# A change to a kernel

A Trainium2 kernel in raw Bass. Each change is traced through the code before it is run; then its result is given, and at the end why.

## The inputs

From the reference program:

~~~python
D_MODEL = 1024
BATCH = 1
SEQ = 512
DEPTH = 1
GRID_W = 64
CTX_LEN = 256
EPS = 1e-6
NA_HEADS = 8
HEAD_DIM = 64
NA_WIDTH = NA_HEADS * HEAD_DIM
NA_ROWS = 8
NA_COLS = 16
ROPE_THETA = 10000.0
SSD_HEADS = 8
SSD_HEAD_DIM = 64
SSD_WIDTH = SSD_HEADS * SSD_HEAD_DIM
SSD_GROUPS = 2
SSD_STATE = 128
SSD_CONV = 3
SSD_CHUNK = 128
GN = SSD_GROUPS * SSD_STATE
XBC_WIDTH = SSD_WIDTH + 2 * GN
MIX_WIDTH = NA_WIDTH + SSD_WIDTH
IN_WIDTH = 3 * NA_WIDTH + SSD_WIDTH + XBC_WIDTH + 2 * SSD_HEADS
D_FF = 2816
FFN_CONV = 3
DEPTH_2 = 2
N_META = 16
ATT_BLOCK = 128
ATT_HEADS = 16
ATT_HEAD_DIM = 64
DN_HEADS = 8
DN_HEAD_DIM = 128
DN_CONV = 4
DN_CHUNK = 64
FFN_DIM = 2816
N_ATTN_LAYERS = (DEPTH_2 + 1) // 2
N_DN_LAYERS = DEPTH_2 // 2
ATT_HD = ATT_HEADS * ATT_HEAD_DIM
DN_HD = DN_HEADS * DN_HEAD_DIM
ATT_IN = 4 * ATT_HD + ATT_HEADS
DN_IN = 4 * DN_HD + 2 * DN_HEADS
NEG = -1e30
_drawn_inputs = setup_inputs
def setup_inputs(seed=0):
    out = dict(first_inputs(seed))
    for name, value in second_inputs(seed + 1).items():
        if name != "x":
            out[name + "_2"] = value
    return out
def setup_inputs(seed=0):
    import zlib
    import numpy as np
    out = dict(_drawn_inputs(seed))
    spreads = {}
    factors = {'rpb': 3.511, 'ssd_conv_b': 7.49, 'ssd_d': 4.266, 'ffn_conv_b': 8.0}
    for name, (base, spread) in spreads.items():
        noise = np.random.default_rng([zlib.crc32(name.encode()), seed]).standard_normal(out[name].shape)
        drawn = base * np.exp(spread * noise) if base else spread * noise
        out[name] = __import__('jax').numpy.asarray(drawn.astype(out[name].dtype))
    for name, factor in factors.items():
        out[name] = (out[name] * factor).astype(out[name].dtype)
    return out
~~~

## The kernel

This version passes the check below. Parts that the changes do not touch are left out, as marked.

~~~python
from collections import deque, namedtuple
from contextlib import ExitStack
import numpy as np
import concourse.bass as bass
from concourse import mybir
F = mybir.dt.float32
R = mybir.dt.float32r
ALU = mybir.AluOpType
ACT = mybir.ActivationFunctionType
AX = mybir.AxisListType
D = 1024
KD = D // 128
S = 512
CT = 256
NM = 16
L = S + NM
EPS = 1e-6
FF = 2816
NF = FF // 128
GROUPS = [(0, 8), (8, 8), (16, 6)]
TILES = [(0, NM)] + [(NM + 128 * i, 128) for i in range(4)]
HALF = [(0, L // 2), (L // 2, L // 2)]
# ... lines 23 to 52 left out
class Signals:
    def __init__(self, handles):
        self.handles = handles
# ... lines 56 to 58 left out
    def mark(self, sem, *event):
        self.count[sem] += 1
        self.value[(sem, *event)] = self.count[sem]
    def at(self, sem, *event):
        return self.value[(sem, *event)]
    def up(self, sem, *event):
        self.sent[sem] += 1
        assert self.value[(sem, *event)] >= self.sent[sem], (sem, event)
        return self.handles[sem]
# ... lines 68 to 70 left out
    def up(self):
        self.n += 1
        return self.sem
# ... lines 74 to 76 left out
    def wait_ge(self, sem, value):
        if self.met.get(sem.name, 0) < value:
            self.eng.wait_ge(sem, value)
            self.met[sem.name] = value
Panel = namedtuple("Panel", "stage m kc spans w k0 c0 group")
SEMS = (
# ... lines 83 to 89 left out
def program(nc, io):
    ctx = ExitStack()
    with ctx:
        handles = {n: ctx.enter_context(nc.semaphore(n)) for n in SEMS}
        sig = Signals(handles)
        at, up = sig.at, sig.up
# ... lines 96 to 98 left out
        def sbt(stack, name, shape, dt=F):
            return stack.enter_context(nc.sbuf_tensor("t_" + name, shape, dt))
        ps = [ctx.enter_context(nc.psum_tensor(f"ps{i}", [128, 512], F)) for i in range(8)]
        MUL, ADD, SUB = ALU.mult, ALU.add, ALU.subtract
# ... lines 103 to 110 left out
        def put(kind, *ix, banks=0, of=4):
# ... lines 112 to 114 left out
            for name in SIGNALS.get(kind, "").split():
                sem, _, tag = name.partition("/")
                sig.mark(sem, kind, *ix, *([tag] if tag else []))
        def bank(*item):
            return banks_at[item]
# ... lines 120 to 129 left out
        roots = [sbt(ctx, f"roots{i}", [128, 20]) for i in range(4)]
# ... lines 131 to 133 left out
        rstd = sbt(ctx, "rstd", [128, S + CT + 4])
# ... lines 135 to 137 left out
        def col(name, i=0, n=1):
            a = COL[name][0] + i
            return vec[:, a:a + n]
# ... lines 141 to 160 left out
        NEAR, LAST = [(NM - 2, 258), (NM + 256, 256)], [(NM, S)]
# ... lines 162 to 192 left out
        WIDE = [("ao", "up2", "down2"), ("up3", "down3")]
        feed_at = {first_of(x) + i: a for a, x in enumerate(("gate", "up2", "rate", "up3")) for i in range(3)}
        FED = set(feed_at)
        slot_of, slot_free, turns = [], [], deque([0, 1])
        for j, p in enumerate(panels):
            wide = next((4 + 2 * i for i, stages in enumerate(WIDE) if p.stage in stages), None)
# ... lines 199 to 250 left out
        def flush(before=1 << 30, now=1 << 30, spare=0):
# ... lines 252 to 285 left out
        def taken(j, then, ended=False, keep=1):
# ... lines 287 to 294 left out
            for sem in read_by(j):
                sig.mark(sem, "take", j)
# ... lines 297 to 360 left out
        norms, squares = [], []
        sqb_turn, sqb_last = [0], [None, None]
        def square_sum(n, acc, src, ready, adders, hold=(), last=KD - 1):
            squares.append((n, acc, src, ready, adders, hold, last))
            return len(squares) - 1
        def halves_of(n):
            return [slice(0, n // 2), slice(n // 2, n)]
# ... lines 368 to 373 left out
        def put_square(q, c):
            adder, last = squares[q][4](c), squares[q][6]
            put("square", q, c)
            if c == last:
                for h in "01":
                    sig.mark("squared", "square", q, c, h)
                    sig.mark("sq_dve", "square", q, c, h)
                take_sqb(("sq_dve", "square", q, c, "1"), "square", q, c)
                return
            sig.mark("squared", "square", q, c)
            if c:
                sig.mark(adder, "square", q, c)
                take_sqb((adder, "square", q, c), "square", q, c)
        def root_of(n, src, ready, scale, dst, hold=(), sums=True):
            norms.append((n, src, ready, scale, dst, hold, sums))
            return len(norms) - 1
        def put_roots(u):
            put("roots", u, banks=1)
            if norms[u][6]:
                sig.mark("summed", "roots", u)
            sig.mark("rooted", "roots", u)
            sig.mark("inverted", "roots", u)
# ... lines 396 to 401 stand in the diff
                sig.mark("rstd_d", "spread", u)
        def put_busy(q, part, n):
            put("busy", q, part, n, banks=1)
        def norm_tiles(n):
            x = 88 if n == L else 128
            return [(t, x) for t in range(0, n, x)]
        def parts_of(n):
            tiles = list(enumerate(norm_tiles(n)))
            return [tiles] if n <= 512 else [tiles[:3], tiles[3:]]
        def norm_tensor(pe, w, held, free):
            def roots_(u):
                n, src, ready, _, _, _, sums = norms[u]
                if not sums:
                    return
                b, = bank("roots", u)
                held(b)
                by_half = ready[0] == "sq_dve"
                if not by_half:
                    w.wait_ge(handles[ready[0]], at(*ready))
                for j, (t0, tn) in enumerate(norm_tiles(n)):
                    if by_half and t0 in (0, n // 2):
                        w.wait_ge(s.sq_dve, at(*ready, "1" if t0 else "0"))
                    ins = pe.matmul(ps[b][0:tn, j:j + 1], src[:, t0:t0 + tn], C("ones", 128, 1), start=True, stop=True)
                ins.then_inc(up("summed", "roots", u), 1)
                free[b] = [(s.rooted, at("rooted", "roots", u))]
            def spread(u):
                n = norms[u][0]
                w.wait_ge(s.inverted, at("inverted", "roots", u))
                w.wait_ge(s.cst_in, 16)
                x = roots[u % 4]
                for b, some in zip(bank("spread", u), parts_of(n)):
                    held(b)
                    a0 = some[0][1][0]
                    for j, (t0, tn) in some:
# ... lines 436 to 441 stand in the diff
                held(b)
                for _ in range(n):
                    pe.matmul(ps[b][:, 0:256], C("ones"), cst[:, 0:256], start=True, stop=True)
                free[b] = ()
            return {"roots": roots_, "spread": spread, "busy": busy}
        def norm_scalar(ac, w):
            def square(q, c):
                n, acc, src, ready, _, hold, end = squares[q]
                if c == end:
                    i, last = sqb_at["square", q, c]
                    if last:
                        w.wait_ge(handles[last[0]], at(*last))
                    for h, t in enumerate(halves_of(n)):
                        for e in ready(c, h):
                            w.wait_ge(handles[e[0]], at(*e))
                        ac.activation(sqb[i][:, t], src(c)[:, t],
                                      ACT.Square).then_inc(up("squared", "square", q, c, str(h)), 1)
                    return
                for e in ready(c):
                    w.wait_ge(handles[e[0]], at(*e))
                if c == 0:
                    for e in hold:
                        w.wait_ge(handles[e[0]], at(*e))
                    ac.activation(acc, src(c), ACT.Square).then_inc(up("squared", "square", q, c), 1)
                    return
                i, last = sqb_at["square", q, c]
                if last:
                    w.wait_ge(handles[last[0]], at(*last))
                ac.activation(sqb[i][:, 0:n], src(c), ACT.Square).then_inc(up("squared", "square", q, c), 1)
            def roots_(u):
                n, src, ready, scale, _, _, sums = norms[u]
                tile, cols = norm_tiles(n)[0][1], len(norm_tiles(n))
                if sums:
                    w.wait_ge(s.summed, at("summed", "roots", u))
                    src = ps[bank("roots", u)[0]]
                else:
                    w.wait_ge(handles[ready[0]], at(*ready))
                w.wait_ge(s.eps_set, 1)
                if u >= 4:
                    w.wait_ge(s.spread, at("spread", "spread", u - 4))
                ac.activation(roots[u % 4][0:tile, 0:cols], src[0:tile, 0:cols], ACT.Sqrt, scale=scale,
# ... lines 483 to 494 stand in the diff
                n, acc, _, _, adders, _, end = squares[q]
                if c == 0 or adders(c) != name:
                    return
                if c == end:
                    i, _ = sqb_at["square", q, c]
                    w.wait_ge(handles[adders(c - 1)], at(adders(c - 1), "square", q, c - 1))
                    for h, t in enumerate(halves_of(n)):
                        w.wait_ge(s.squared, at("squared", "square", q, c, str(h)))
                        eng.tensor_tensor(acc[:, t], acc[:, t], sqb[i][:, t], ADD).then_inc(up(name, "square", q, c, str(h)), 1)
                    return
                w.wait_ge(s.squared, at("squared", "square", q, c))
                if c > 1:
                    w.wait_ge(handles[adders(c - 1)], at(adders(c - 1), "square", q, c - 1))
                i, _ = sqb_at["square", q, c]
                eng.tensor_tensor(acc, acc, sqb[i][:, 0:n], ADD).then_inc(up(name, "square", q, c), 1)
            return square
        def norm_vector(dv, w):
            def roots_(u):
                n = norms[u][0]
# ... lines 514 to 530 stand in the diff
            def load(r):
                kind, i = stream[r]
                if r >= NRAW:
                    was, k = stream[r - NRAW]
                    if was == "cut":
                        w.wait_ge(handles[low_on[k]], at(low_on[k], "cut", k))
                    else:
                        w.wait_ge(s.mod_part, at("mod_part", "mod", k))
                elif r < 2:
                    w.wait_ge(s.squared, at("squared", "turn_x", 4 + r))
# ... lines 541 to 570 left out
            return cut
        def tensor_mm(pe, w, held, free):
            def mm(j, k, n):
                p, slot = panels[j], slot_of[j]
                high, low = operand[p.stage, p.group] if (p.stage, p.group) in operand else operand[p.stage]
                wt, a = ((wh, high), (wh, low), (wl, high))[n]
                first, last = k == 0 and n == 0, k == p.kc - 1 and n == (1 if j in FED else 2)
                if first:
                    w.wait_ge(s.wh_cut, at("wh_cut", "cut", j))
                    for i in range(len(p.spans)):
# ... lines 581 to 592 stand in the diff
                    ins.then_inc(up("mm_done", j), 1)
                    for i in range(len(p.spans)):
                        free[bank_of(j, i)] = [(handles[e], at(e, "take", j)) for e in read_by(j)]
            return mm
        def evac(j):
            p = panels[j]
            return [(ps[bank_of(j, i)][:, 0:tn], t0, tn) for i, (t0, tn) in enumerate(p.spans)]
        NW = S + CT + 1
        s1 = ExitStack()
# ... lines 602 to 750 left out
        def front_scalar(ac, w):
            def turn_x(i):
                _, n, dst, t0 = comes[i]
                if i < 6:
                    w.wait_ge(slot_in[7 + i], 16)
                    if i >= 2:
                        w.wait_ge(s.squared, at("squared", "turn_x", i - 2))
                    ac.activation(rows_of(raw[i % 2]), xin[i], ACT.Square,
                                  accum_out=ssq[:, i:i + 1]).then_inc(up("squared", "turn_x", i), 1)
# ... lines 760 to 764 left out
            def silu_c():
# ... lines 766 to 769 left out
                ac.activation(cs32[:, :, 1], col("c_ctx", 0, 8), ACT.Silu).then_inc(up("cs_ready", "silu_c"), 1)
# ... lines 771 to 776 left out
            def norm1(c, x):
                a, n, g = (0, S, 0) if x == "x" else (S, CT, 1)
                i, _ = sqb_at["norm1", c, x]
                w.wait_ge(s.normed, at("normed", "norm1", c, x))
                ac.activation(hh[:, c, a:a + n], sqb[i][:, 0:n], ACT.Identity, bias=mod[:, c, g:g + 1],
                              scale=1.0).then_inc(up("hi_set", "norm1", c, x), 1)
            return {"turn_x": turn_x, "silu_c": silu_c, "ada_mm": ada_mm, "norm1": norm1}
        def front_vector(dv, w, st):
# ... lines 785 to 810 left out
            def low1(c, x):
                a, n, g = (0, S, 0) if x == "x" else (S, CT, 1)
                i, _ = sqb_at["norm1", c, x]
# ... lines 814 to 1084 left out
        def first_vector(dv, w, st):
            recip_at = {}
            def rope(i):
                b, = bank("rope", i)
                p = rope_j(i)
                dst = qT[:, i, :] if i < 4 else kT[:, i - 4, 0:S]
# ... lines 1091 to 1195 left out
        STATES = [(d, ORDERS[d][n], n == 0) for n in range(5) for d in range(2)]
# ... lines 1197 to 1293 left out
        def scan_tensor(pe, w, held, free):
# ... lines 1295 to 1329 left out
            def state_(k):
                d, c, _ = STATES[k]
# ... lines 1332 to 1377 left out
        def scan_scalar(ac, w):
            def mix(j):
                b, = bank("mix", j)
                w.wait_ge(s.turned, at("turned", "mix", j))
                for m in range(4):
                    src = ps[b][:, 128 * m:128 * m + 128].rearrange("p (w r) -> p r w", r=8)
                    dst = mh[:, m, 0:S].rearrange("p (r w) -> p r w", w=64)[:, :, 16 * j:16 * j + 16]
# ... lines 1385 to 1416 left out
            def norm2(c):
                i, _ = sqb_at["norm2", c]
                w.wait_ge(s.normed, at("normed", "norm2", c))
                ac.activation(fhh[:, c, :], sqb[i][:, 0:S], ACT.Identity, bias=mod[:, SH2 + c, 0:1],
                              scale=1.0).then_inc(up("hi_set", "norm2", c), 1)
# ... lines 1422 to 1443 left out
        def scan_vector(dv, w, st):
# ... lines 1445 to 1469 left out
            def state_(k):
                d, c, _ = STATES[k]
# ... lines 1472 to 1524 left out
            def yout(u):
# ... lines 1526 to 1536 left out
                dst = zs[:, 2 * g:2 * g + 2, 128 * c:128 * c + 128]
                w.wait_ge(s.scaled, at("scaled", "yout", u, "a1"))
                dv.tensor_tensor(dst, dst, yt[:, :, :], MUL).then_inc(up("scaled", "yout", u, "b"), 1)
            def mixs(m):
# ... lines 1541 to 1545 left out
                if m % 2 == 0:
                    w.wait_ge(s.hi_set, at("hi_set", "mixs", m))
                    w.wait_ge(s.normed, at("normed", "mixs", m))
                    dv.tensor_tensor(ml[:, 4 + m, :], zs[:, m, :], mh[:, 4 + m, :].bitcast(F),
                                     SUB).then_inc(up("lo_dve", "mixs", m), 1)
            def take_gated(j):
# ... lines 1552 to 1555 left out
                if p.stage == "down1":
                    was = wo_j + p.m if p.group == 0 else first_of("down1", p.group - 1) + p.m
                    w.wait_ge(s.took_d, at("took_d", "take", was))
                    w.wait_ge(s.squared, at("squared", "square", SQ_1, p.m, *("1" if p.m == KD - 1 else "")))
                dv.scalar_tensor_tensor(out=xl[p.m], in0=evac(j)[0][0], scalar=mod[:, 16 + n, 0:1], in1=xl[p.m],
                                        op0=MUL, op1=ADD).then_inc(up("took_d", "take", j), 1)
            def gain2():
                w.wait_ge(s.mod_set, at("mod_set", "modset", 23))
                dv.scalar_tensor_tensor(out=gain1[:, 2, :], in0=mod[:, SC2:SC2 + 8, 0], scalar=1.0,
                                        in1=col("norm2_w", 0, 8), op0=ADD, op1=MUL).then_inc(up("scaled", "gain2"), 1)
            def norm2(c):
                i, last = sqb_at["norm2", c]
                w.wait_ge(s.rstd_a, at("rstd_a", "spread", NORM_1))
                w.wait_ge(s.scaled, at("scaled", "gain2"))
                w.wait_ge(s.took_d, at("took_d", "take", wo_j + c))
                w.wait_ge(handles[last[0]], at(*last))
# ... lines 1572 to 1575 left out
                dv.scalar_tensor_tensor(out=fhl[:, c, :], in0=sqb[i][:, 0:S], scalar=mod[:, SH2 + c, 0:1],
                                        in1=fhh[:, c, :].bitcast(F), op0=ADD,
                                        op1=SUB).then_inc(up("lo_dve", "norm2", c), 1)
            def fconv(f):
# ... lines 1580 to 1583 left out
                if f >= 2:
                    w.wait_ge(s.hi_set, at("hi_set", "glu", f - 2))
                    w.wait_ge(s.lo_dve, at("lo_dve", "glu", f - 2))
                dv.tensor_scalar(y, u[:, 0:S], col("fconv_w0", f), col("fconv_b", f), MUL, ADD).then_inc(st.up(), 1)
# ... lines 1588 to 1602 left out
            def glu(f):
# ... lines 1604 to 1607 left out
                dv.tensor_tensor(fl[:, k, :], gy[f % 2][:, :], fh[:, k, :].bitcast(F),
                                 SUB).then_inc(up("lo_dve", "glu", f), 1)
# ... lines 1610 to 1612 left out
        def scan_gpsimd(po, w, st):
            def x1_(c):
# ... lines 1615 to 1621 left out
                ins.then_inc(up("pool_x", "x1", c), 1)
            def state_(k):
                d, c, _ = STATES[k]
# ... lines 1625 to 1630 left out
                po.tensor_tensor(heads(xw[k % 4][:, :]), heads(xtm[:, c, :]), over(wend[:, c, 8:16], 64),
                                 MUL).then_inc(up("pool_x", "state", k), 1)
            def prep(u):
                c, g = divmod(u, 2)
                for d in range(2):
                    x = 2 * (u % 2) + d
                    w.wait_ge(s.exped, at("exped", "prep", u, f"c{d}"))
                    po.tensor_tensor(four(Cs[x][:, :]), four(Cs[x][:, :]),
                                     xbc[:, 6 + g, TOK[c]:TOK[c] + 128].unsqueeze(1).broadcast_to([128, 4, 128]),
                                     MUL).then_inc(up("pool_x", "prep", u, f"c{d}"), 1)
# ... lines 1641 to 1645 left out
            def gp_zero():
                w.wait_ge(s.scaled, at("scaled", "gain2"))
                po.memset(gp[0][:, :], 0.0)
                po.memset(gp[1][:, :], 0.0).then_inc(up("pool_x", "gp_zero"), 1)
            return {"x1": x1_, "state": state_, "prep": prep, "mixs": mixs, "gp_zero": gp_zero}
        xa = [xT[:, c, :] for c in range(KD)]
# ... lines 1652 to 1684 left out
        def ffn_and_slots(n):
            with ExitStack() as sb_:
                high_low = [sbt(sb_, f"{x}{n}", [128, 8, L], R) for x in ("ffh", "ffl")]
                pads = [sbt(sb_, f"ffp{n}{i}", [128, L + 2]) for i in range(2)]
                rows = [sbt(sb_, f"ffy{n}{i}", [128, L]) for i in range(4)]
# ... lines 1690 to 1737 left out
        for stage in ("gate", "pair", "sig"):
# ... lines 1739 to 1747 left out
        for x in THIRD_AT:
            for y, all_ in zip(x, (wh, wl)):
                all_.append(y.rearrange("p a n -> p (a n)")[:, 0:D].rearrange("p (k n) -> p k n", k=KD))
        for x in wide_at[0] + wide_at[1]:
            for y, all_ in zip(x, (wh, wl)):
                all_.append(y)
        rows4 = [[x, y, *(z[:, 0:L] for z in sqb)] for x, y in (tq, ffn[0][2][0:2], cq, ffn[1][2][0:2])]
        AHEAD = [("mix_pre0", hh0, hl0), ("ffn_pre0", hh0, hl0), ("mix_pre1", hh1, hl1), ("ffn_pre1", fhh1, fhl1)]
        POST, PRE, rows_hold = {0: NORM_2}, {}, {}
        FROM = [0, 0, 0, 0, NM]
        SEEN = [slice(0, L), slice(NM, L)]
        def on_pool(q, c):
# ... lines 1760 to 1767 stand in the diff
        def feed_of(a):
            def feed(what, c):
# ... lines 1770 to 1775 stand in the diff
                        put("rows", a, 0, banks=2)
                    put("rowsq", a, c)
                elif what == "low":
                    put("low", a, c)
                elif c == 2:
                    put("rows", a, 1)
                    banks_at["rows", a, 1] = bank("rows", a, 0)
                    sig.mark("copied", "rows", a)
                    sqb_last[:] = [("summed", "rows", a, 1)] * 2
                elif c == 4:
                    PRE[a] = root_of(L, ssum, ("copied", "rows", a), 1.0 / D, rstd,
                                     [("step_x", "x", a, KD - 1, "a") if a else ("step_x", "x", a, KD - 1)])
# ... lines 1788 to 1795 left out
        def post_sums(q, stage, group):
            j0 = first_of(stage, group)
            n = square_sum(L - FROM[q], ssum[:, 0:L - FROM[q]], lambda m: STEPS[q][0][m][:, FROM[q]:L],
                           lambda m, h=1: take_by_half(j0 + m, h),
                           lambda m: "sq_dve" if m == KD - 1 else "sq_pool")
            POST[q] = (n, stage)
            return lambda j, m: put_square(n, m)
        def post_root(q):
            POST[q] = root_of(L - FROM[q], ssum, ("sq_dve", "square", POST[q][0], KD - 1), 1.0 / D, rstd)
            last = q == 4
            if not last:
                put_busy(POST[q], 0, 4)
            put_roots(POST[q])
            if not last:
                put_busy(POST[q], 1, 1)
            put_spread(POST[q])
# ... lines 1812 to 1818 stand in the diff
            up_, down = f"up{n + 2}", f"down{n + 2}"
            if n == 0:
                put("ffn_zero", n)
            def then_up(j, m):
                f = GROUPS[panels[j].group][0] + m // 2
                put(f"uconv{m % 2}", n, f)
            for g in range(3):
                gemm((up_,), then_up, feed=None if g else feed_of(a), group=g)
                gemm((down,), post_sums(q, down, 2) if g == 2 else None, tail=g == 2, group=g, two=True)
            flush()
            post_root(q)
            ready_at[up_] = lambda p, k: [("lo_dve", "low", a, k)]
# ... lines 1831 to 1833 left out
        ASPLIT = [(0, 0, 16), (1, 0, 144), (2, 0, 272), (3, 0, 400), (4, 0, 400), (4, 400, 128)]
        BSPLIT = [(0, 0, 264), (0, 264, 264), (1, 128, 400), (2, 256, 272), (3, 384, 144), (4, 512, 16)]
        SIGNALS.update({
            "log_gates": "turned scaled sp_in/0 sp_out/0", "gates_log": "sp_in/1 sp_out/1", "gates_end": "sp_done",
            "cumulated": "turned copied/0 copied/1 scaled", "split_c": "turned hi_set copied lo_dve",
            "att_consts": "hi_set lo_dve", "pair_sq": "squared", "sig_act": "act_fn",
# ... lines 1840 to 1947 left out
        def then_qkv(j, m):
# ... lines 1949 to 1953 left out
            rest = [lambda i=i: tap(h, x, i) for i in (1, 2, 3)] + [lambda: silu_of(h, x)]
# ... lines 1955 to 2093 left out
        def forget_tensor(pe, w, held, free):
# ... lines 2095 to 2133 left out
            def row_max(p, i):
                n, a, wide = ASPLIT[i]
# ... lines 2136 to 2157 left out
            def turn_max(p):
                bs = bank("turn_max", p)
                w.wait_ge(s.maxed, at("maxed", "row_max", p, 5))
                for b, some in zip(bs, (TILES[0:3], TILES[3:5])):
                    held(b)
                    for t0, tn in some:
                        a0 = some[0][0]
# ... lines 2165 to 2168 left out
            def weights(p, i):
                k, q0, wide = BSPLIT[i]
# ... lines 2171 to 2186 left out
            def mixing(p, half):
                bo, bs_ = bank("mixing", p, half)
                q0, wide = HALF[half]
# ... lines 2190 to 2209 left out
        def roots_scalar(ac, w, u, src, w_, scale):
            x, full, rest = roots[u % 4], w_ * (L // 128), L % 128
# ... lines 2212 to 2215 left out
        def forget_scalar(ac, w):
# ... lines 2217 to 2242 left out
            def pair_sq(p, m):
# ... lines 2244 to 2247 left out
                ac.activation(tq[m][:, :], (aq, ak)[m][p % 3][:, :],
                              ACT.Square).then_inc(up("squared", "pair_sq", p, m), 1)
# ... lines 2250 to 2254 left out
            def sig_act(p):
                d = aog[p % 2][:, :]
                w.wait_ge(s.took_d, at("took_d", "take", first_of("sig", p)))
# ... lines 2258 to 2273 left out
            def weights(p, i):
                k, q0, wide = BSPLIT[i]
# ... lines 2276 to 2302 left out
        def roots_vector(dv, w, u, w_):
            x, full, rest = roots[u % 4], w_ * (L // 128), L % 128
            dv.reciprocal(x[:, 0:full], x[:, 0:full])
            return dv.reciprocal(x[0:rest, full:full + w_], x[0:rest, full:full + w_])
        def scaled_by_rstd(dv, w, j, a, part_=slice(0, 128)):
# ... lines 2308 to 2311 left out
        def forget_vector(dv, w, st):
            def take_gate(j):
                w.wait_ge(s.rstd_a, at("rstd_a", "spread", PRE[0]))
                w.wait_ge(s.rstd_d, at("rstd_d", "spread", PRE[0]))
# ... lines 2316 to 2335 left out
            def att_consts():
                w.wait_ge(s.rstd_a, at("rstd_a", "spread", NORM_2))
# ... lines 2338 to 2342 left out
                dv.tensor_copy(sel[:, :], inv[:, 0:16]).then_inc(up("lo_dve", "att_consts"), 1)
            def split_c():
# ... lines 2345 to 2347 left out
                dv.tensor_tensor(c2[96:112, :], cT[:, :], c2[0:16, :].bitcast(F),
                                 SUB).then_inc(up("lo_dve", "split_c"), 1)
# ... lines 2350 to 2362 left out
            def pair_norm(p, m):
# ... lines 2364 to 2367 left out
                w.wait_ge(s.lo_dve, at("lo_dve", "att_consts"))
                dv.scalar_tensor_tensor(out=d, in0=d, scalar=col("k_norm") if m else qn8[:, :], in1=tq[m][:, :], op0=MUL,
                                        op1=MUL).then_inc(up("normed", "pair_norm", p, m), 1)
            def row_max(p, i):
                n, _, wide = ASPLIT[i]
# ... lines 2373 to 2385 left out
            def mixing(p, half):
                bo, bs_ = bank("mixing", p, half)
                q0, wide = HALF[half]
# ... lines 2389 to 2391 left out
                dv.reciprocal(inv[:, :], ps[bs_][:, 0:wide]).then_inc(up("inverted", "mixing", p, half), 1)
# ... lines 2393 to 2404 left out
            def take_down(j):
# ... lines 2406 to 2412 left out
                w.wait_ge(handles[name], at(name, "take", was))
# ... lines 2414 to 2418 left out
            return {"log_gates": log_gates, "gates_log": gates_log, "gates_end": gates_end,
                    "cumulated": cumulated, "att_consts": att_consts, "split_c": split_c,
                    "pair_norm": pair_norm, "row_max": row_max, "mixing": mixing, "gated": gated}, {
                "gate": take_gate, "pair": take_pair, "sig": take_sig, "ao": take_ao, "down2": take_down, "down3": take_down,
# ... lines 2423 to 2429 left out
        def stream_scalar(ac, w):
            def rowsq(a, c):
                e = x_done(a, c)
                w.wait_ge(handles[e[0]], at(*e))
                if c >= 4:
                    w.wait_ge(s.summed, at("summed", "rows", a, 0))
                elif c >= 2 and rows_hold[a][c - 2]:
                    e = rows_hold[a][c - 2]
                    w.wait_ge(handles[e[0]], at(*e))
                ac.activation(rows4[a][c % 4][:, 0:L], xa[c], ACT.Square).then_inc(up("squared", "rowsq", a, c), 1)
            def rows(a, h):
                if h == 0:
                    return
                w.wait_ge(s.summed, at("summed", "rows", a, 1))
                for b, (t0, tn) in zip(bank("rows", a, 1), HALF):
                    ins = ac.activation(ssum[:, t0:t0 + tn], ps[b][:, 0:tn], ACT.Copy)
                ins.then_inc(up("copied", "rows", a), 1)
# ... lines 2447 to 2452 stand in the diff
            def uconv(n, f, par):
                kind = f"uconv{par}"
                _, fp, fy = ffn[n]
                g = next(i for i, (g0, gn) in enumerate(GROUPS) if f < g0 + gn)
                k = f - GROUPS[g][0]
                y = fy[2 * (f % 2) + par][:, :]
                w.wait_ge(s.took_d, at("took_d", "take", first_of(f"up{n + 2}", g) + 2 * k + par))
                if f >= 2 and par == 0:
                    w.wait_ge(s.lo_pool, at("lo_pool", "uconv1", n, f - 2))
# ... lines 2462 to 2464 left out
                ac.activation(y[:, t], fp[par][:, t], ACT.Copy,
                              scale=col(f"f{n}c0", f + NF * par)).then_inc(up("copied", kind, n, f), 1)
# ... lines 2467 to 2487 left out
        def stream_tensor(pe, w, held, free):
            def rows(a, h):
                bs = bank("rows", a, h)
                for b, (t0, tn) in zip(bs, HALF):
                    if h == 0:
                        held(b)
                    for i in range(4):
                        w.wait_ge(s.squared, at("squared", "rowsq", a, 4 * h + i))
                        ins = pe.matmul(ps[b][32 * i:32 * i + 32, 0:tn], C("first", 128, 32), rows4[a][i][:, t0:t0 + tn],
                                        start=h == 0, stop=h == 1)
                    free[b] = [(s.copied, at("copied", "rows", a))]
                ins.then_inc(up("summed", "rows", a, h), 1)
            def turn_out(c0, i):
                b, = bank("turn_out", c0, i)
                held(b)
                for j in range(4):
                    e = x_done(4, c0 + j)
                    w.wait_ge(handles[e[0]], at(*e))
                for j in range(4):
                    ins = pe.transpose(ps[b][:, 128 * j:128 * j + 128],
                                       xT[:, c0 + j, NM + 128 * i:NM + 128 * i + 128], C("ident"))
                ins.then_inc(up("turned", "turn_out", c0, i), 1)
                free[b] = [(handles[out_by(c0, i)], at(out_by(c0, i), "turn_out", c0, i))]
            return {"rows": rows, "turn_out": turn_out}
        def stream_vector(dv, w, st):
            def x_(q, c):
                w.wait_ge(s.rstd_a, at("rstd_a", "spread", POST[q]))
                if q == 0:
                    dv.scalar_tensor_tensor(out=xl[c], in0=xl[c], scalar=col("final_norm_w", c), in1=rstd[:, 0:S],
# ... lines 2517 to 2522 stand in the diff
                dv.scalar_tensor_tensor(out=rows[c][:, t], in0=rows[c][:, t], scalar=col(name, c),
                                        in1=rstd[:, 0:L - FROM[q]], op0=MUL,
                                        op1=MUL).then_inc(up("step_x", "x", q, c, "a"), 1)
                if not on_pool(q, c):
                    w.wait_ge(s.step_x, at("step_x", "x", q, c, "a"))
                    dv.tensor_tensor(xa[c][:, t], xa[c][:, t], rows[c][:, t], ADD).then_inc(up("step_x", "x", q, c), 1)
            def low_(a, c):
                name, high, low = AHEAD[a]
                e = x_done(a, c)
                w.wait_ge(handles[e[0]], at(*e))
                w.wait_ge(s.hi_set, at("hi_set", "high", a, c))
                dv.scalar_tensor_tensor(out=low[:, c, :], in0=xa[c], scalar=col(name, c), in1=high[:, c, :].bitcast(F),
                                        op0=MUL, op1=SUB).then_inc(up("lo_dve", "low", a, c), 1)
            def take_up(j):
# ... lines 2537 to 2539 left out
                if n == 0:
                    w.wait_ge(s.pool_x, at("pool_x", "ffn_zero", n))
                w.wait_ge(s.rstd_a, at("rstd_a", "spread", PRE[2 * n + 1]))
                w.wait_ge(s.rstd_d, at("rstd_d", "spread", PRE[2 * n + 1]))
# ... lines 2544 to 2546 left out
            def uconv(n, f, par):
                kind = f"uconv{par}"
                _, fp, fy = ffn[n]
                y, u, t0 = fy[2 * (f % 2) + par][:, SEEN[n]], fp[par], SEEN[n].start
                w.wait_ge(s.copied, at("copied", kind, n, f))
                dv.scalar_tensor_tensor(out=y, in0=u[:, 1 + t0:1 + L], scalar=col(f"f{n}c1", f + NF * par), in1=y,
# ... lines 2553 to 2572 left out
        def stream_gpsimd(po, w, st):
            def x_(q, c):
                if on_pool(q, c):
                    w.wait_ge(s.step_x, at("step_x", "x", q, c, "a"))
                    t = slice(FROM[q], L)
                    po.tensor_tensor(xa[c][:, t], xa[c][:, t], STEPS[q][0][c][:, t],
                                     ADD).then_inc(up("pool_x", "x", q, c), 1)
            def ffn_zero(n):
                w.wait_ge(s.rstd_a, at("rstd_a", "spread", POST[2 * n + 1]))
                for par in range(2):
                    ins = po.memset(ffn[n][1][par][:, 0:2], 0.0)
                ins.then_inc(up("pool_x", "ffn_zero", n), 1)
            def uconv1(n, f):
                g = next(i for i, (g0, gn) in enumerate(GROUPS) if f < g0 + gn)
                k = f - GROUPS[g][0]
                high, low = ffn[n][0]
# ... lines 2589 to 2643 left out
        def delta_tensor(pe, w, held, free):
# ... lines 2645 to 2658 left out
            def l2_rows(G):
                bs = bank("l2_rows", G)
                for x in range(2):
                    for b, (t0, tn) in zip(bs[2 * x:2 * x + 2], HALF):
                        held(b)
                        for e in range(4):
                            w.wait_ge(s.squared, at("squared", "dsilu", 4 * G + e, x))
# ... lines 2666 to 2668 left out
                    ins.then_inc(up("summed", "l2_rows", G, "qk"[x]), 1)
# ... lines 2670 to 2679 left out
            def fsum(G):
                for b, (t0, tn) in zip(bank("fsum", G), HALF):
                    held(b)
                    for e in range(4):
                        w.wait_ge(s.squared, at("squared", "fsq", G, e))
# ... lines 2685 to 2687 left out
                ins.then_inc(up("summed", "fsum", G), 1)
            def fmul(G, e):
                w.wait_ge(s.hi_set, at("hi_set", "share_set"))
                w.wait_ge(s.lo_dve, at("lo_dve", "froot", G))
# ... lines 2692 to 2839 left out
        def delta_scalar(ac, w):
# ... lines 2841 to 2855 left out
            def dconv(h, x):
# ... lines 2857 to 2859 left out
                ac.activation((dq, dk, dv_)[x][:, h, :], pad2[m % 2][:, 0:L], ACT.Copy,
                              scale=col("dnc0", 8 * x + h)).then_inc(up("copied", "dconv", h, x), 1)
# ... lines 2862 to 2871 left out
            def share_set():
                w.wait_ge(s.cst_in, 16)
                ac.activation(share[:, :], C("ones", 128, 1), ACT.Copy,
                              scale=1.0 / 32).then_inc(up("hi_set", "share_set"), 1)
# ... lines 2876 to 2903 left out
            def uz(G, n):
                u = unit_at(G, n)
                w.wait_ge(s.multiplied, at("multiplied", "uz", G, n))
                ac.activation(u.B("TF")[0:64, :, 64:128], u.S4(bank("uz", G, n)[0])[0:64], ACT.Copy,
                              scale=-1.0).then_inc(up("copied", "uz", G, n), 1)
# ... lines 2909 to 2911 left out
            def froot(G):
                r, high, _ = froots[G]
# ... lines 2914 to 2930 left out
        def delta_vector(dv, w, st):
# ... lines 2932 to 3022 left out
            def froot(G):
                r, high, low = froots[G]
# ... lines 3025 to 3028 left out
                dv.tensor_tensor(low, r, high.bitcast(F), SUB).then_inc(up("lo_dve", "froot", G), 1)
# ... lines 3030 to 3128 left out
                dv.tensor_tensor(ol1[:, m, :], y, oh1[:, m, :].bitcast(F), SUB).then_inc(up("lo_dve", "fmul", G, e), 1)
# ... lines 3130 to 3144 left out
                po.tensor_tensor(u.qv, u.qv, u.ex(), MUL).then_inc(up("pool_x", "ub", G, n), 1)
# ... lines 3146 to 3152 left out
                po.tensor_tensor(y, y, ogT[:, m, :], MUL).then_inc(up("pool_x", "fmul", G, e), 1)
# ... lines 3154 to 3176 left out
        def _(sp):
# ... lines 3178 to 3181 left out
        def _(pe):
# ... lines 3183 to 3191 left out
        def _(ac):
# ... lines 3193 to 3201 left out
        def _(dv):
# ... lines 3203 to 3207 left out
        def _(po):
# ... lines 3209 to 3250 left out
def layout(inputs):
# ... lines 3252 to 3254 left out
    def rows(v):
# ... lines 3256 to 3306 left out
~~~

## The check

Each version is built for the chip and then run in the instruction-level simulator with its race detector on. The run must end, and the outputs must be finite and agree with the reference within bounds. A version can fail by a data race, a semaphore race, a deadlock, NaN or inf, wrong values, a read of memory that it has not written, or a refusal by the build. The simulator fills memory that was never written with NaN and refuses most reads of bytes that still belong to an earlier tile.

## Change 1, to the kernel above

~~~diff
--- before.py
+++ after.py
@@ -396,6 +396,8 @@
         def put_spread(u):
             n = norms[u][0]
             put("spread", u, banks=1 if n <= 512 else 2)
+            if n > 512:
+                sig.mark("spread", "spread", u, "0")
             sig.mark("spread", "spread", u)
             sig.mark("rstd_a", "spread", u)
             if n > 512:
@@ -436,6 +438,8 @@
                         ins = pe.matmul(ps[b][:, t0 - a0:t0 - a0 + tn], x[0:tn, j:j + 1].to_broadcast([tn, 128]),
                                         C("ident", tn, tn), start=True, stop=True)
                     free[b] = [(s.rstd_d, at("rstd_d", "spread", u)) if a0 else (s.rstd_a, at("rstd_a", "spread", u))]
+                    if n > 512 and not a0:
+                        ins.then_inc(up("spread", "spread", u, "0"), 1)
                 ins.then_inc(up("spread", "spread", u), 1)
             def busy(q, part, n):
                 b, = bank("busy", q, part, n)
@@ -483,12 +487,14 @@
                               bias=eps[0:tile, 0:1]).then_inc(up("rooted", "roots", u), 1)
             def spread(u):
                 n, _, _, _, dst, hold, _ = norms[u]
-                w.wait_ge(s.spread, at("spread", "spread", u))
-                for e in hold:
-                    w.wait_ge(handles[e[0]], at(*e))
-                b, some = bank("spread", u)[0], parts_of(n)[0]
-                wide = some[-1][1][0] + some[-1][1][1]
-                ac.activation(dst[:, 0:wide], ps[b][:, 0:wide], ACT.Copy).then_inc(up("rstd_a", "spread", u), 1)
+                for i, (b, some) in enumerate(zip(bank("spread", u), parts_of(n))):
+                    w.wait_ge(s.spread, at("spread", "spread", u, *(["0"] if n > 512 and i == 0 else [])))
+                    for e in hold:
+                        w.wait_ge(handles[e[0]], at(*e))
+                    a0, wide = some[0][1][0], sum(x[1][1] for x in some)
+                    name = "rstd_d" if i else "rstd_a"
+                    ac.activation(dst[:, a0:a0 + wide], ps[b][:, 0:wide],
+                                  ACT.Copy).then_inc(up(name, "spread", u), 1)
             return {"square": square, "roots": roots_, "spread": spread}
         def adding(eng, w, name):
             def square(q, c):
@@ -514,17 +520,7 @@
                 x = roots[u % 4][0:norm_tiles(n)[0][1], 0:len(norm_tiles(n))]
                 w.wait_ge(s.rooted, at("rooted", "roots", u))
                 dv.reciprocal(x, x).then_inc(up("inverted", "roots", u), 1)
-            def spread(u):
-                n, _, _, _, dst, hold, _ = norms[u]
-                if n <= 512:
-                    return
-                w.wait_ge(s.spread, at("spread", "spread", u))
-                for e in hold:
-                    w.wait_ge(handles[e[0]], at(*e))
-                b, some = bank("spread", u)[1], parts_of(n)[1]
-                a0, wide = some[0][1][0], some[-1][1][0] + some[-1][1][1] - some[0][1][0]
-                dv.tensor_copy(dst[:, a0:a0 + wide], ps[b][:, 0:wide]).then_inc(up("rstd_d", "spread", u), 1)
-            return {"roots": roots_, "spread": spread, "square": adding(dv, w, "sq_dve")}
+            return {"roots": roots_, "square": adding(dv, w, "sq_dve")}
         operand = {}
         ready_at = {}
         def sync_load(sp, w):
@@ -581,12 +577,15 @@
                         held(bank_of(j, i))
                 if k == 0 and n == 2:
                     w.wait_ge(handles[low_on[j]], at(low_on[j], "cut", j))
+                halved = n == 0 and j in FED and x_by_half(feed_at[j], k)
                 if n == 0 and j in FED:
-                    w.wait_ge(s.hi_set, at("hi_set", "high", feed_at[j], k))
+                    w.wait_ge(s.hi_set, at("hi_set", "high", feed_at[j], k, *(["0"] if halved else [])))
                 elif n == (1 if j in FED else 0):
                     for e in ready_at[p.stage](p, k):
                         w.wait_ge(handles[e[0]], at(*e))
                 for i, (t0, tn) in enumerate(p.spans):
+                    if halved and i:
+                        w.wait_ge(s.hi_set, at("hi_set", "high", feed_at[j], k))
                     ins = pe.matmul(ps[bank_of(j, i)][:, 0:tn], wt[slot][:, k, :], a[:, k, t0:t0 + tn], start=first,
                                     stop=last)
                 if last:
@@ -1760,8 +1759,13 @@
             return q == 4 and c % 2
         def x_done(q, c):
             return ("pool_x" if on_pool(q, c) else "step_x", "x", q, c)
+        def x_by_half(q, c):
+            return c == 0 and q in (1, 2, 3)
         def put_x(q, c):
             put("x", q, c)
+            if x_by_half(q, c):
+                sig.mark("step_x", "x", q, c, "a0")
+                sig.mark("step_x", "x", q, c, "0")
             if q:
                 sig.mark("step_x", "x", q, c, "a")
             sig.mark("pool_x" if on_pool(q, c) else "step_x", "x", q, c)
@@ -1770,6 +1774,9 @@
                 if what == "high":
                     put_x(a, c)
                     put("high", a, c)
+                    if x_by_half(a, c):
+                        sig.mark("hi_set", "high", a, c, "0")
+                    sig.mark("hi_set", "high", a, c)
                     if c == 0:
                         rows_hold[a] = list(sqb_last)
                     if c == 4:
@@ -1812,7 +1819,7 @@
             if not last:
                 put_busy(POST[q], 2, 6)
         SIGNALS.update({
-            "high": "hi_set", "low": "lo_dve", "rowsq": "squared", "rows": "summed", "ffn_zero": "pool_x",
+            "low": "lo_dve", "rowsq": "squared", "rows": "summed", "ffn_zero": "pool_x",
             "uconv0": "copied conved act_fn", "uconv1": "copied conved normed hi_set lo_pool",
         })
         def conv_ffn(n, a, q):
@@ -2447,6 +2454,15 @@
             def high_(a, c):
                 name, high, _ = AHEAD[a]
                 e = x_done(a, c)
+                if x_by_half(a, c):
+                    t, rest = halves_of(L)
+                    w.wait_ge(handles[e[0]], at(*e, "0"))
+                    ac.activation(high[:, c, t], xa[c][:, t], ACT.Copy,
+                                  scale=col(name, c)).then_inc(up("hi_set", "high", a, c, "0"), 1)
+                    w.wait_ge(handles[e[0]], at(*e))
+                    ac.activation(high[:, c, rest], xa[c][:, rest], ACT.Copy,
+                                  scale=col(name, c)).then_inc(up("hi_set", "high", a, c), 1)
+                    return
                 w.wait_ge(handles[e[0]], at(*e))
                 ac.activation(high[:, c, :], xa[c], ACT.Copy,
                               scale=col(name, c)).then_inc(up("hi_set", "high", a, c), 1)
@@ -2517,6 +2533,17 @@
                                             op0=MUL, op1=MUL).then_inc(up("step_x", "x", q, c), 1)
                     return
                 rows, name = STEPS[q]
+                if x_by_half(q, c):
+                    for h, t in enumerate(halves_of(L)):
+                        if h:
+                            w.wait_ge(s.rstd_d, at("rstd_d", "spread", POST[q]))
+                        tags = [["a0", "0"], ["a"]][h]
+                        dv.scalar_tensor_tensor(out=rows[c][:, t], in0=rows[c][:, t], scalar=col(name, c), in1=rstd[:, t],
+                                                op0=MUL, op1=MUL).then_inc(up("step_x", "x", q, c, tags[0]), 1)
+                        w.wait_ge(s.step_x, at("step_x", "x", q, c, tags[0]))
+                        dv.tensor_tensor(xa[c][:, t], xa[c][:, t], rows[c][:, t],
+                                         ADD).then_inc(up("step_x", "x", q, c, *tags[1:]), 1)
+                    return
                 t = slice(FROM[q], L)
                 if not FROM[q]:
                     w.wait_ge(s.rstd_d, at("rstd_d", "spread", POST[q]))
~~~

### Trace

1. Inventory, in diff order.
- `put_spread`: one more mark on `spread`, tag "0", when n > 512.
- PE `spread`: an increment after the first bank's last matmul.
- ACT `spread`: copies both banks to `dst`, raising `rstd_a` and then `rstd_d`.
- DVE `spread`: removed, with its wait on `spread` and its `hold` waits.
- `mm`: `halved` chooses hi_set "0" for span 0 and the full mark for later spans.
- `x_by_half`, `put_x`: q in 1, 2, 3 with c = 0; marks a0, 0, a, plain on `step_x`.
- `feed`: marks hi_set for `high` by hand; SIGNALS loses "high".
- ACT `high_`: two activations over `halves_of(L)`.
- DVE `x_`: four instructions, by halves.

2. Does `spread` count in order? For n = 528, marks run "0", then plain. PE loops over `parts_of(528)`: the first part holds tiles at 0, 88, 176 (a0 = 0), so `not a0` gives "0"; the second holds 264, 352, 440, and the final `ins.then_inc` gives plain. Each increment is on a matmul, and the Trainium skill's PSUM page says matmuls complete in program order. With n = 512 only the plain mark exists, and ACT's tag list is then empty. `roots_` for u + 4 waits on the plain mark, after both parts. The counts match.

3. Are the bounds in ACT's `spread` right? i = 0: a0 = 0, wide = 88 * 3 = 264, writing dst[:, 0:264]. i = 1: a0 = 264, wide = 264, writing 264:528. For a norm of 768 columns the widths would be 384 and 384, within `rstd`'s 772. ACT may read PSUM and write SBUF, fp32. While ACT reads bank 0, PE writes the other bank, so no bank is shared. `free[b]` names rstd_a for the first bank and rstd_d for the second, which are the increments ACT now makes after its reads.

4. The removed DVE block: who reads the second part of `rstd`? `take_gate` and `take_up` wait on both rstd_a and rstd_d. `x_` waits on rstd_d before its second half, and in the unsplit path when FROM is 0. `norm2` uses NORM_1, whose length is not printed beside it; `fhl` is S wide there, one part. Overwrites: PRE carries a hold on ("x", a, 7, "a"), the last DVE read of rstd in `x_`, and ACT now waits for it before each part. POST has no hold, but in `conv_ffn` its sums follow the down takes, which follow the earlier up takes on DVE. Front readers are left out.

5. `step_x` for q = 1, c = 0. Marks: a0, 0, a, plain. DVE: h = 0 sends `tags[0]` = a0, then `*tags[1:]` = "0"; h = 1 sends "a", then the empty tuple, plain. The order agrees. The product is read back after `w.wait_ge(s.step_x, ... tags[0])`, so the same-engine read after write is covered. Half 0 reads rstd[:, 0:264], which rstd_a covers exactly; half 1 waits for rstd_d. `on_pool` is true only for q = 4, so `x_done` names step_x.

6. `hi_set` for a = 1, c = 0. Marks "0", then plain; ACT raises "0" after columns 0:264 and plain after 264:528. For c > 0 or a = 0 only the plain mark is made, by the same `sig.mark` that now replaces the SIGNALS entry. Does some other place put "high"? None is printed. Operands are as before, only sliced, and `xa[c][:, t]` waits on the "0" step. `low_` and `rowsq` take `x_done`, plain, and `low_` also waits for the plain hi_set.

7. Now PE. With j in FED, n = 0, k = 0, a in 1..3, span 0 waits for hi_set "0", which covers `high[:, 0, 0:264]` only. Does span 0 always end at or before 264? With HALF the spans are (0, 264) and (264, 264): span 0 reads 0:264, span 1 waits for plain. That holds for full-width stages such as up2 and rate.

8. Is every fed stage full width? `feed_at` lists "gate", "up2", "rate", "up3", so a = 3 is up3. The code defines `NEAR, LAST = [(NM - 2, 258), (NM + 256, 256)], [(NM, S)]`, that is (14, 258) and (272, 256). The assignment of spans to panels is left out. The printed code does show where such spans fit: `SEEN = [slice(0, L), slice(NM, L)]` makes ffn 1 produce only columns 16:528, `FROM[4] = NM` makes the sums and the x step after its down stage start at 16, and a three-tap convolution over columns 16 on needs two earlier ones, starting at 14. NEAR is exactly that input range, so up3 is the stage it fits.

9. Trace a = 3, first up3 panel, k = 0, n = 0. `x_by_half(3, 0)` is true. PE waits for ("hi_set", "high", 3, 0, "0"), then for i = 0, t0 = 14, tn = 258 reads `fhh1[:, 0, 14:272]`. Columns 264:272 belong to ACT's second activation, `high[:, c, rest]` with rest = 264:528. That instruction is issued after the "0" increment and further waits for the plain step_x, which follows two more DVE instructions and rstd_d. The plain hi_set wait stands only before i = 1. So eight columns are read with nothing ordering the write before them, and nothing ordering the read before the write.

10. Could another PE wait cover it? The wait on wh_cut concerns weights. `rows(3, 0)` waits on rowsq, which comes after `high_` on ACT, but it is put when c == 4 of the feed, and the k = 0 products of the fed panels are meant to run before that; the interleaving is left out. The spread of POST[3] precedes `x_` altogether. The later FED panels would be covered by the first panel's i = 1 wait, the first one is not.

11. Weighing. Semaphore counts, PSUM banks, operand forms and the rstd move all close. The open fault is span 0 of up3 crossing the 264 boundary: PE reads fhh1 columns 264:272 against ACT's write. The detector would report this before any value comparison; stale data could also make values wrong, but later. The doubt left is the unseen span assignment and feed interleaving. The forecast is a data race on the high operand of the last FFN.

Verdict before the run: it fails with a data race (chance of passing: 14 in 100).

### Result

The version failed with a data race.

~~~text
RaceCondition: Single-core race (core 0)
WRITE(t_fhh1) without proper synchronization with prior op READ(t_fhh1) which is PE instruction #13644, but this WRITE is only synchronized with PE instructions through #13637.
Prior Instruction I-16277 :  PE Matmult wait:S[hi_set]>=124 out=[dt.float32@ps2_set:[[512, 128], [1, 258]]] in=[dt.float32r@t_fhh1_set+14:[[4224, 128], [1, 258]], dt.float32r@t_wh1_set:[[1024, 128], [1, 128]]] start_tensor_calc=True stop_tensor_calc=False tile_size=(128, 128) tile_position=(0, 0) 
Current Instruction I-21849 : ACT Activation wait:S[step_x]>=48 out=[dt.float32r@t_fhh1_set+264:[[4224, 128], [1, 264]]] in=[dt.float32@t_xT_set+264:[[4224, 128], [1, 264]], 0, dt.float32@t_vec_set+288:[[707, 128], [1, 1]], 0] func=ActivationFunctionType.Copy  update:S[hi_set]++1
~~~

## Trying a fix

Step 9 found it: PE's read `t_fhh1_set+14`, 258 wide, reaches column 272 after `hi_set>=124`, while ACT's write `+264` waits for `step_x>=48`. The plain `hi_set` wait must precede any span ending beyond `L // 2`; moving the split would outrun `rstd_a`'s 264 columns.

~~~diff
--- before.py
+++ after.py
@@ -585,5 +585,5 @@
                         w.wait_ge(handles[e[0]], at(*e))
                 for i, (t0, tn) in enumerate(p.spans):
-                    if halved and i:
+                    if halved and t0 + tn > L // 2:
                         w.wait_ge(s.hi_set, at("hi_set", "high", feed_at[j], k))
                     ins = pe.matmul(ps[bank_of(j, i)][:, 0:tn], wt[slot][:, k, :], a[:, k, t0:t0 + tn], start=first,
~~~

Span (14, 258) ends at 272, so PE now takes the plain `hi_set` before reading it; span (0, 264) still needs only "0", and its partner (264, 264) takes the plain one. No mark or increment changes, and ACT's second activation needs nothing from this matmul, so no new cycle appears. What remains is a hidden fault in the moved `rstd` copy, whose readers are partly left out, or later in the run. Chance of passing: 88 in 100.

The patched version passed the check.

The run confirms that awaiting the plain mark before a span past `L // 2` removes the race; the patched version was not run on a chip. The patch cures the fault. It gives up the up3 overlap: both `NEAR` spans end past 264, so there the "0" mark no longer starts any product early. Another place to mend is the split itself, at 272 in `high_` and `x_`, with the first half then also waiting for `rstd_d`.

## Why change 1 failed

The marks that a reader has waited for must together cover every column that it reads; that rule comes from the code. Before the change, PE waited for the one mark that followed the copy of the whole row, so any span was covered.

A chip could be harmed too (not run): the Trainium skill's architecture page says engines run in parallel, synchronize only through semaphores, and that unsynced access to the same memory is a real hazard.

The trace in hindsight. Step 9 decided it, and it holds: the message confirms the tensor, and its order has the matmul first and the ACT write later.

Step 8 inferred that up3 uses `NEAR`, since the assignment of spans to panels is left out; the offset 14 and width 258 in the message bear this out for span 0. Step 10 left the feed interleaving open; the message's "only synchronized with PE instructions through #13637" shows that this read was not ordered before the write, and the report itself that no wait had ordered it after.

Step 4 left the front readers of `rstd` out; the patched version's pass shows no fault there in the simulator. No second fault showed.

To carry over. When one completion mark is split into marks for parts of a row, compare each split column with every consumer's span, including consumers whose spans do not divide the row evenly. If the split moves, check the producer's own inputs at the new boundary too.
